# A change to a kernel

A Trainium2 kernel in raw Bass. Each change is traced through the code before it is run; then its result is given, and at the end why.

## The inputs

From the reference program:

~~~python
D_MODEL = 1024
BATCH = 1
SEQ = 256
DEPTH = 2
MEM_LEN = 256
HEAD_DIM = 64
N_SELF_HEADS = 12
N_KV_HEADS_SWA = 3
N_CROSS_HEADS = 4
SWA_WINDOW = 128
BLOCK = 128
ROPE_THETA = 10000.0
D_FF = 3584
N_EXPERTS = 8
TOP_K = 2
RMS_EPS = 1e-6
N_MIXERS = 2
MAX_START = 4096
SELF_W = N_SELF_HEADS * HEAD_DIM
KV_W_SWA = N_KV_HEADS_SWA * HEAD_DIM
CROSS_W = N_CROSS_HEADS * HEAD_DIM
IN_W_SWA = SELF_W + 2 * KV_W_SWA + CROSS_W
IN_W_SB = 3 * SELF_W + CROSS_W
MIX_W = SELF_W + CROSS_W
kernel_name = "hybrid_swa_stickbreak_memx_moe"
_drawn_inputs = setup_inputs
def setup_inputs(seed: int = 0) -> dict:
    key = jax.random.key(seed)
    ks = jax.random.split(key, 32)
    f32 = jnp.float32
    def nrm(k, shape, fan_in):
        return jax.random.normal(k, shape, f32) * (fan_in ** -0.5)
    def gain(k):
        return 1.0 + 0.05 * jax.random.normal(k, (D_MODEL,), f32)
    x = jax.random.normal(ks[0], (BATCH, SEQ, D_MODEL), f32)
    mem = jax.random.normal(ks[1], (BATCH, MEM_LEN, D_MODEL), f32)
    start = jax.random.randint(ks[2], (BATCH, 1), 0, MAX_START, dtype=jnp.int32)
    positions = start + jnp.arange(SEQ, dtype=jnp.int32)[None, :]
    return {
        "x": x,
        "mem": mem,
        "positions": positions,
        "l0_attn_pre_g": gain(ks[3]),
        "l0_mem_g": gain(ks[4]),
        "l0_w_in": nrm(ks[5], (D_MODEL, IN_W_SWA), D_MODEL),
        "l0_w_mem_kv": nrm(ks[6], (D_MODEL, 2 * CROSS_W), D_MODEL),
        "l0_sinks": 0.5 * jax.random.normal(ks[7], (N_SELF_HEADS,), f32),
        "l0_w_out": nrm(ks[8], (MIX_W, D_MODEL), MIX_W),
        "l0_attn_post_g": gain(ks[9]),
        "l0_ffn_pre_g": gain(ks[10]),
        "l0_w_gate": nrm(ks[11], (D_MODEL, D_FF), D_MODEL),
        "l0_w_up": nrm(ks[12], (D_MODEL, D_FF), D_MODEL),
        "l0_w_down": nrm(ks[13], (D_FF, D_MODEL), D_FF),
        "l0_ffn_post_g": gain(ks[14]),
        "l1_attn_pre_g": gain(ks[15]),
        "l1_mem_g": gain(ks[16]),
        "l1_w_in": nrm(ks[17], (D_MODEL, IN_W_SB), D_MODEL),
        "l1_w_mem_kv": nrm(ks[18], (D_MODEL, 2 * CROSS_W), D_MODEL),
        "l1_w_out": nrm(ks[19], (MIX_W, D_MODEL), MIX_W),
        "l1_attn_post_g": gain(ks[20]),
        "l1_ffn_pre_g": gain(ks[21]),
        "l1_w_router": nrm(ks[22], (D_MODEL, N_EXPERTS), D_MODEL),
        "l1_w_gate": nrm(ks[23], (N_EXPERTS, D_MODEL, D_FF), D_MODEL),
        "l1_w_up": nrm(ks[24], (N_EXPERTS, D_MODEL, D_FF), D_MODEL),
        "l1_w_down": nrm(ks[25], (N_EXPERTS, D_FF, D_MODEL), D_FF),
        "l1_ffn_post_g": gain(ks[26]),
    }
def setup_inputs(seed=0):
    import zlib
    import numpy as np
    out = dict(_drawn_inputs(seed))
    spreads = {}
    factors = {'l1_mem_g': 8.0}
    for name, (base, spread) in spreads.items():
        noise = np.random.default_rng([zlib.crc32(name.encode()), seed]).standard_normal(out[name].shape)
        drawn = base * np.exp(spread * noise) if base else spread * noise
        out[name] = __import__('jax').numpy.asarray(drawn.astype(out[name].dtype))
    for name, factor in factors.items():
        out[name] = (out[name] * factor).astype(out[name].dtype)
    return out
~~~

## The kernel

This version passes the check below. Parts that the changes do not touch are left out, as marked.

~~~python
from contextlib import ExitStack
import concourse.bass as bass
from concourse import mybir
P = 128
D = 1024
KD = D // P
S = 256
NT = S // P
HD = 64
NH = 12
NKV = 3
NC = 4
# ... lines 13 to 18 left out
NE = 8
CAP = 96
# ... lines 21 to 53 left out
U32 = mybir.dt.uint32
NORMS = ["l0_mem_g", "l0_attn_pre_g", "l0_attn_post_g", "l0_ffn_pre_g", "l1_mem_g", "l0_ffn_post_g",
         "l1_attn_pre_g", "l1_attn_post_g", "l1_ffn_pre_g", "l1_ffn_post_g"]
MEM0, PRE0, POST0, FPRE0, MEM1, FPOST0, PRE1, POST1, FPRE1, FPOST1 = range(len(NORMS))
NORM_ORDER = [(MEM0, 0), (MEM0, 1), (PRE0, 0), (PRE0, 1), (POST0, 0), (FPRE0, 0), (POST0, 1), (FPRE0, 1),
# ... lines 59 to 64 stand in the diff
PAIR_BEFORE = {p: PAIRS[n - 2] for n, p in enumerate(PAIRS) if n >= 2}
MIX1 = (6, 4)
STORES = (((0, D),), ((0, D // 2), (D // 2, D)))
G = 32
NGRP = CAP // G
# ... lines 70 to 73 left out
class Banks:
# ... lines 75 to 77 left out
        self.at = {}
# ... lines 79 to 81 left out
        self.at[label] = (bank, n + 1)
        return self.drained[bank], n
    def full(self, label):
        bank, n = self.at[label]
        return self.filled[bank], n
    def empty(self, label):
        bank, n = self.at[label]
        return self.drained[bank], n
    def full_sem(self, label):
        return self.filled[self.at[label][0]]
    def empty_sem(self, label):
        return self.drained[self.at[label][0]]
def trunk(nc, t):
    with ExitStack() as ctx:
        def sb(name, shape, dt=F32):
            return ctx.enter_context(nc.sbuf_tensor(name, shape, dt))
        def sem(name):
            return ctx.enter_context(nc.semaphore(name))
# ... lines 100 to 108 left out
        hres = sb("hres", [P, NT, D])
# ... lines 110 to 112 left out
        xn = sb("xn", [P, NT, D])
        reg_a = sb("reg_a", [P, 2 * D])
        reg_b = sb("reg_b", [P, 2 * D])
        with ExitStack() as low:
            mixT = low.enter_context(nc.sbuf_tensor("mixT", [P, KD, S], F32))
        mixT_r = sb("mixT_r", [P, KD, S], F32R)
        gains = sb("gains", [P, NG, D])
        with ExitStack() as low:
            work = low.enter_context(nc.sbuf_tensor("work", [P, 5632], F32))
        sb("work_below", [P, 5632])
        ident = sb("ident", [P, P])
# ... lines 124 to 127 left out
        iota_s = sb("iota_s", [P, P])
        iota_i = work[:, 0:P].bitcast(I32)
        before = work[:, P:2 * P]
# ... lines 131 to 138 left out
        sinks = sb("sinks", [P, NH])
        nsinks = sb("nsinks", [P, NH])
        mhalf = sb("mhalf", [P, 1])
# ... lines 142 to 154 stand in the diff
        mask2 = sb("mask2", [P, NT, 2, NE])
        chosen = sb("chosen", [P, NT, NE])
# ... lines 157 to 159 left out
        rank = sb("rank", [P, NT, NE])
# ... lines 161 to 181 left out
        psum = ctx.enter_context(nc.psum_tensor("psum", [P, 8, 512], F32))
        memT = reg_a[:, :].rearrange("p (k s) -> p k s", k=KD)
        xT = reg_b[:, :].rearrange("p (k s) -> p k s", k=KD)
# ... lines 185 to 209 left out
        picked = picked_flat.rearrange("p (g k s) -> p g k s", g=NGRP, k=KD)
# ... lines 211 to 214 left out
        pick = work[:, 2560:2816].rearrange("p (t s) -> p t s", t=NT)
# ... lines 216 to 220 left out
        pickT = mixT_r[:, 0:3, :].rearrange("p n (t s) -> p n t s", t=NT)
        LAST_SLOTS = ((0, 0, CAP, 0), (0, CAP, P, 0), (1, 0, 2 * G, G), (1, 2 * G, P, G))
# ... lines 223 to 229 stand in the diff
        ys = nc.dram_tensor("ys", (SLOTS + P, D), F32, kind="Internal").ap()
        table = nc.dram_tensor("table", (NJ * P, 4), I32, kind="Internal").ap()
# ... lines 232 to 239 left out
        def bank(b, lo=0, hi=512):
            return psum[:, b, lo:hi]
# ... lines 242 to 249 left out
        small_in = sem("small_in")
        gain_row_in, ones_ok = [sem(f"gain_row{i}_in") for i in range(2)], sem("ones_ok")
        row_hi, row_lo = sem("row_hi"), sem("row_lo")
        gain_in = [sem(f"gain{i}_in") for i in range(NG)]
        consts, ident_ok = sem("consts"), sem("ident_ok")
        summed, rstd_ok, scaled, added = sem("summed"), sem("rstd_ok"), sem("scaled"), sem("added")
        act_chain, dve_chain, pool_chain = sem("act_chain"), sem("dve_chain"), sem("pool_chain")
        angles, sines = sem("angles"), sem("sines")
        roped = sem("roped")
        max_ok, norm_ok = sem("max_ok"), sem("norm_ok")
# ... lines 260 to 273 stand in the diff
        zeros_ok, cleared, pick_last_ok = sem("zeros_ok"), sem("cleared"), sem("pick_last_ok")
        parts_in = [sem(f"parts{tt}_in") for tt in range(NT)]
        whole_in = [sem(f"whole{tt}_in") for tt in range(NT)]
        end_squared, end_gained = sem("end_squared"), sem("end_gained")
# ... lines 278 to 283 left out
        bk = Banks(filled, drained)
# ... lines 285 to 306 left out
        for kind, b, half in pieces:
# ... lines 308 to 353 left out
        cut1_free = {}
# ... lines 355 to 381 left out
        def _(pe):
# ... lines 383 to 396 left out
            def begin(label, b):
                s, n = bk.fill(label, b)
                if n > 0:
                    pe.wait_ge(s, n)
            def end(ins, label):
# ... lines 402 to 408 stand in the diff
                        for c in range(4):
                            k = 4 * hf + c
                            ins = pe.transpose(bank(banks[2 * tt + hf], c * P, (c + 1) * P),
                                               src[:, tt, k * P:(k + 1) * P], ident[:, :])
                        end(ins, label)
            def turned(tag, tt=None):
                for u in range(NT):
                    if tt in (None, u):
                        for hf in range(2):
                            pe.wait_ge(*bk.empty((tag, u, hf)))
            def memory_kv(layer, srcT, banks):
# ... lines 420 to 422 left out
                for half in range(2):
                    w.landed(half)
                    for tt in range(NT):
                        pe.wait_ge(*bk.empty(("mem0T", tt, half)))
# ... lines 427 to 496 left out
            def scores(u, layer, i, tt, q, k, keys):
                lo, hi = keys
                masked = layer == 0 and i < NKV
                K = hi - lo
# ... lines 501 to 802 left out
            def drained_all(*labels):
                for label in labels:
                    pe.wait_ge(*bk.empty(label))
# ... lines 806 to 809 left out
            drained_all(("qcT", 1), ("kmT", 1), ("vm", 1))
# ... lines 811 to 816 left out
            drained_all(("q", 2), ("k", 2))
# ... lines 818 to 827 left out
            drained_all(("v1b", 0), ("v1b", 1))
            stick_weigh(4, 4)
            stick_weigh(5, 5)
            drained_all(("q", 0), ("k", 0))
# ... lines 832 to 836 left out
            drained_all(("v1a", 0), ("v1a", 1))
            stick_weigh(0, 4)
            stick_weigh(1, 5)
            drained_all(("q", 1), ("k", 1))
            stick_scores(2)
            stick_scores(3)
            def mix_part1(tt, hf, ks):
                label = ("mix", 1, tt, hf)
                if tt == 0 and ks[0] == 0:
                    begin(label, MIX1[tt] + hf)
                for k in ks:
                    if k < 6 or hf == 0:
                        i, c = 10 + 2 * (k // 4) + hf, k % 4
                    else:
                        i, c = CUT1 - 1, k % 2
                    wait_cut1(i)
                    w = cut1_at(i, 2 if i >= CUT1 - 2 else 4)
                    ins = thrice(bank(MIX1[tt] + hf), mix1(k, slice(tt * P, (tt + 1) * P)),
                                 [y[:, c, :] for y in w], k == (0, 4)[tt], k == 3)
# ... lines 856 to 868 stand in the diff
            mix_part1(0, 0, (4, 5, 6, 7))
            ins = mix_part1(1, 0, (4, 5, 6, 7))
            ins.then_inc(used, 1)
            n_used[0] += 1
            cut1_free[12] = (used, n_used[0])
# ... lines 874 to 885 left out
            for hf in range(2):
                mix_part1(1, hf, (0, 1))
            mix_late(1)
            def keep_running(n):
                pe.wait_ge(drained[1], bk.count[1])
# ... lines 891 to 925 stand in the diff
            pe.matmul(bank(5, 0, NE), before_b[:, :], chosen_b[:, 0, :], start=True, stop=True)
            pe.matmul(bank(5, NE, 2 * NE), ones_b[:, :], chosen_b[:, 0, :], start=True, stop=False)
            pe.matmul(bank(5, NE, 2 * NE), before_b[:, :], chosen_b[:, 1, :], start=False, stop=True)
            pe.matmul(bank(5, 2 * NE, 3 * NE), ones_b[:, :], chosen_b[:, 0, :], start=True, stop=False)
            ins = pe.matmul(bank(5, 2 * NE, 3 * NE), ones_b[:, :], chosen_b[:, 1, :], start=False, stop=True)
            end(ins, ("rank",))
# ... lines 932 to 943 stand in the diff
                pe.wait_ge(drained[b], bk.count[b])
            def expert_job(j, last, second_half=None):
# ... lines 946 to 1030 left out
        def _(act):
# ... lines 1032 to 1036 left out
            def copy(label, out, src, scale=None):
                act.wait_ge(*bk.full(label))
                act.activation(out, src, ACT.Copy, scale=1.0 if scale is None else scale)\
                    .then_inc(bk.empty_sem(label), 1)
            def square_sum(norm, tt, out, src):
                act.activation(out, src, ACT.Square, accum_out=ssq[:, norm, tt:tt + 1]).then_inc(summed, 1)
# ... lines 1043 to 1047 left out
            def exps(u, i, layer, nk):
                K = nk * P
# ... lines 1050 to 1055 left out
                for b in range(2):
                    for s2 in range(2):
                        h = 2 * s2 + b
                        ins = act.activation(probs[:, u % 2, b, s2, 0:K], bank(2 * (u % 2) + b, s2 * K, (s2 + 1) * K),
                                             ACT.Exp, scale=SCALE, bias=nmax[:, u, h:h + 1],
                                             accum_out=psum_e[:, u, h:h + 1])
# ... lines 1062 to 1157 left out
            def pre_norm(norm, tt, n_added):
                act.wait_ge(added, n_added + tt + 1)
                square_sum(norm, tt, (spare if norm == FPRE1 else xn)[:, tt, :], hres[:, tt, :])
# ... lines 1161 to 1217 left out
            def soft_high_in(p):
                for b in range(2):
                    act.wait_ge(*bk.empty(("z", p, b)))
                    act.activation(soft_hi[:, p % 2, b], soft[:, p % 2, b], ACT.Copy).then_inc(soft_high, 1)
            def stick_exp(p):
                for b in range(2):
                    act.wait_ge(*bk.full(("zc", p, b)))
                if p in PAIR_BEFORE:
                    act.wait_ge(*bk.full(("os", PAIR_BEFORE[p])))
                for b in range(2):
                    ins = act.activation(stick[:, p % 2, b, :], bank(2 * (p % 2) + b, 0, 384), ACT.Exp)
                    ins.then_inc(bk.empty_sem(("zc", p, b)), 1)
# ... lines 1230 to 1274 left out
            cut_high1st(14)
            stick_exp(2)
# ... lines 1277 to 1314 stand in the diff
                def gate(blk):
                    w = FB_E[blk] // QUAD
# ... lines 1317 to 1319 left out
                    act.activation(act_e[:, 0:NGRP * w].rearrange("p (g c) -> p g c", g=NGRP),
                                   psum[:, 0:NGRP, 0:w], ACT.Silu).then_inc(gate_out, 1)
                gate(0)
                gate(1)
                if last:
# ... lines 1325 to 1333 left out
                    for tt in range(NT):
                        act.wait_ge(whole_in[tt], 16)
                        act.activation(psum[:, 2 + 2 * tt:4 + 2 * tt, :].rearrange("p a b -> p (a b)"), part0[:, tt, :],
                                       ACT.Copy).then_inc(below_ok, 1)
# ... lines 1338 to 1348 left out
                act.activation(y_sb[0:G, 512:1024], psum[3 * G:4 * G, 6, :], ACT.Copy).then_inc(y_low_ok, 1)
                act.activation(y_sb[0:CAP, 0:512], psum[0:CAP, 6, :], ACT.Copy,
                               scale=gate_of[0:CAP, bass.ds(j, 1)]).then_inc(y_out, 1)
# ... lines 1352 to 1358 left out
            for tt in range(NT):
                act.wait_ge(back_full, tt + 1)
                for hf in range(2):
                    if hf == 1:
                        act.wait_ge(end_gained, 2 * tt + 1)
                    act.activation(spare[:, tt, hf * 512:(hf + 1) * 512], bank(2 + 2 * tt + hf), ACT.Square,
                                   scale=D ** -0.5, accum_out=ssq2[:, tt, hf:hf + 1]).then_inc(end_squared, 1)
        @block.vector
        def _(dve):
# ... lines 1368 to 1372 left out
            def copy(label, out, src, scale=None):
                dve.wait_ge(*bk.full(label))
                ins = dve.tensor_copy(out, src) if scale is None else \
                    dve.tensor_scalar(out, src, scale, None, ALU.mult)
                ins.then_inc(bk.empty_sem(label), 1)
            def inverse_rms(norm, tt):
                dve.wait_ge(rstd_ok, NORM_COUNT[norm, tt])
            def gain_here(norm, tt):
                if tt == 0:
                    dve.wait_ge(gain_in[norm % NG], 16 * (norm // NG))
            def scale_rows(norm, tt, out, src):
                gain_here(norm, tt)
                inverse_rms(norm, tt)
# ... lines 1386 to 1392 stand in the diff
                    copy(label, dst[:, 4:8, tt * P:(tt + 1) * P],
# ... lines 1394 to 1400 stand in the diff
            def post_norm(norm, tt, labels, out):
                at = bk.at[labels + (tt, 0)][0]
                gain_here(norm, tt)
                dve.wait_ge(summed, NORM_COUNT[norm, tt])
                add_normed(norm, tt, out, psum[:, at:at + 2, :].rearrange("p a b -> p (a b)"))
                for hf in range(2):
                    dve.sem_inc(bk.empty_sem(labels + (tt, hf)), 1)
            def pre_norm(norm, tt, src):
                scale_rows(norm, tt, xn[:, tt, :], src[:, tt, :])
            def row_max(u, layer, i, tt, nk):
                K = nk * P
                for b in range(2):
                    dve.wait_ge(*bk.full(("s", u, b)))
                src = psum[:, 2 * (u % 2):2 * (u % 2) + 2, 0:2 * K].rearrange("p b (h k) -> p b h k", h=2)
# ... lines 1415 to 1420 left out
                else:
                    dve.tensor_scalar(nmax[:, u, :], nmax[:, u, :], -SCALE, None, ALU.mult).then_inc(max_ok, 1)
            def normalise(u, layer, i, nk):
                for b in range(2):
                    dve.wait_ge(*bk.empty(("s", u, b)))
# ... lines 1426 to 1450 left out
            def lower_part(label, out, src, high):
                n_part[0] += 1
                dve.wait_ge(part_hi, n_part[0])
                dve.tensor_tensor(out, src, high.bitcast(F32), ALU.subtract).then_inc(bk.empty_sem(label), 1)
            def cut_rest(m, n, count):
                dve.wait_ge(hi_ok, count)
                dve.tensor_tensor(w_lo[:, m % CUT, :], raw[:, n % RAW, :],
                                  w_hi[:, m % CUT, :].bitcast(F32), ALU.subtract).then_inc(lo_ok, 1)
# ... lines 1459 to 1464 left out
            def cut_rest_in(i):
                dve.wait_ge(hi_ok, i + 1)
                hi, lo = cut0_parts(i)
                dve.tensor_tensor(lo, cut0_raw(i), hi.bitcast(F32), ALU.subtract).then_inc(lo_ok, 1)
            def scale_first(norm, src):
                b = bk.at["gain", norm, 0][0]
                for hf in range(2):
                    dve.wait_ge(*bk.full(("gain", norm, hf)))
                for tt in range(NT):
                    inverse_rms(norm, tt)
# ... lines 1475 to 1481 stand in the diff
            dve.tensor_tensor(row_parts[1], gains[0:1, PRE0, :], row_parts[0].bitcast(F32), ALU.subtract)\
                .then_inc(row_lo, 1)
            scale_first(MEM0, memb)
            drain_turned("mem0T", memT)
            scale_first(PRE0, hres)
# ... lines 1487 to 1490 left out
            cut_rest_in(2)
            dve.wait_ge(small_in, 16 * 3)
# ... lines 1493 to 1498 stand in the diff
            a, n = rope_s[:, 0, :, :], rope_s[:, 1, :, :]
            link(dve.tensor_scalar(n, a, 1.0 / TWO_PI, ROUND, ALU.mult, ALU.add))
            link(dve.tensor_scalar(n, n, -ROUND, None, ALU.add))
            for part in (TP1, TP2, TP3):
                link(dve.scalar_tensor_tensor(out=a, in0=n, scalar=-part, in1=a, op0=ALU.mult, op1=ALU.add))
# ... lines 1504 to 1513 left out
            for n, (tag, tt) in enumerate(ROPE):
# ... lines 1515 to 1520 left out
                dve.wait_ge(*bk.full(label))
# ... lines 1522 to 1528 left out
                ins.then_inc(bk.empty_sem(label), 1)
                dve.wait_ge(*bk.empty(label))
                if tag == "b":
                    dve.wait_ge(*bk.full(("qT", "a", tt)))
# ... lines 1533 to 1593 left out
            def softplus(p):
                x = soft[:, p % 2, :, :]
                dve.wait_ge(soft_a, PAIR_COUNT[p])
                for b in range(2):
                    dve.scalar_tensor_tensor(out=x[:, b, :], in0=bank(2 * (p % 2) + b, 0, 384), scalar=0.0,
                                             in1=x[:, b, :], op0=ALU.max, op1=ALU.add)\
                        .then_inc(bk.empty_sem(("z", p, b)), 1)
# ... lines 1601 to 1649 left out
            soft_low_in(2)
            soft_low_in(3)
            cut_rest1st(13)
# ... lines 1653 to 1685 stand in the diff
                link(dve.max(top_v[:, tt, :], logits))
                dve.max_index(top_i[:, tt, :], top_v[:, tt, :], logits).then_inc(bk.empty_sem(("logits", tt)), 1)
            dve.wait_ge(*bk.empty(("logits", 0)))
            dve.wait_ge(*bk.empty(("logits", 1)))
# ... lines 1690 to 1695 left out
            dve.wait_ge(*bk.full(("rank",)))
            dve.scalar_tensor_tensor(out=rank[:, :, :], in0=bank(5, 0, NT * NE).rearrange("p (t e) -> p t e", t=NT),
                                     scalar=1.0, in1=chosen[:, :, :], op0=ALU.add, op1=ALU.mult)\
# ... lines 1699 to 1710 stand in the diff
            dve.wait_ge(*bk.empty(("rank",)))
            link(dve.tensor_scalar(slot_of[:, :, :], rank[:, :, :], -1.0, None, ALU.add))
            link(dve.tensor_scalar(over[:, 1, :], over[:, 0, :], float(CAP), None, ALU.is_gt))
            link(dve.scalar_tensor_tensor(out=over[:, 3, :], in0=over[:, 0, :], scalar=float(2 * CAP),
                                          in1=over[:, 1, :], op0=ALU.is_gt, op1=ALU.add))
            link(dve.tensor_tensor_scan(over[:, 2, :], ones[:, 0:NE], over[:, 3, :], 0.0, ALU.mult, ALU.add))
            for c in range(2):
                dve.tensor_scalar(job_f[:, MAX_OVER + c:MAX_OVER + c + 1], over[:, 2, NE - 1:NE], float(NE - c), None,
                                  ALU.add)
            link(dve.tensor_tensor(over_sel[:, :, :], over[:, 2, :].unsqueeze(1).to_broadcast((P, MAX_OVER, NE)),
# ... lines 1721 to 1728 stand in the diff
            link(dve.reciprocal(gate2[:, :, 2:3], gate2[:, :, 2:3]))
            link(dve.tensor_tensor(gate2[:, :, 3:4], gate2[:, :, 1:2], gate2[:, :, 2:3], ALU.mult))
            dve.tensor_copy(entry[:, :, :, 2:3].bitcast(F32), gate2[:, :, 2:4].unsqueeze(3))
            dve.wait_ge(slots_ok, 1)
            for tt in range(NT):
                for c in range(2):
                    ins = dve.scalar_tensor_tensor(out=junk8[:, 0:NE], in0=slot_of[:, tt, :], scalar=1.0,
                                                   in1=mask2[:, tt, c, :], op0=ALU.mult, op1=ALU.mult,
# ... lines 1737 to 1742 stand in the diff
                    x = hid_e[:, 0:NGRP * w]
                    if blk == 1:
# ... lines 1745 to 1747 left out
                    dve.tensor_tensor(x.rearrange("p (g c r) -> p g c r", g=NGRP, r=G),
                                      act_e[:, 0:NGRP * w].rearrange("p (g r c) -> p g c r", g=NGRP, r=G),
                                      psum[:, NGRP:2 * NGRP, 0:w].rearrange("p g (r c) -> p g c r", r=G),
                                      ALU.mult).then_inc(up_out, 1)
# ... lines 1752 to 1755 left out
                if not last:
                    dve.wait_ge(rows_in, 16 * NGRP * j + 16 * NGRP)
# ... lines 1758 to 1781 left out
                dve.tensor_scalar(y_sb[0:CAP, 512:1024], y_sb[0:CAP, 512:1024], gate_of[0:CAP, bass.ds(j, 1)], None,
                                  ALU.mult).then_inc(y_rows, 1)
# ... lines 1784 to 1791 left out
            def end_gain(tt, hf):
                if hf == 1:
                    dve.wait_ge(back_full, tt + 1)
                else:
                    dve.wait_ge(end_squared, 2 * tt + 1)
                cs = slice(hf * 512, (hf + 1) * 512)
                dve.tensor_tensor(part1[:, tt, cs], bank(2 + 2 * tt + hf), gains[:, FPOST1 % NG, cs], ALU.mult)\
                    .then_inc(end_gained, 1)
            def end_rows(tt):
                inverse_rms(FPOST1, tt)
                dve.wait_ge(end_gained, 2 * tt + 2)
                for lo, hi in STORES[tt]:
                    dve.scalar_tensor_tensor(out=hres[:, tt, lo:hi], in0=part1[:, tt, lo:hi],
                                             scalar=rstd[:, FPOST1, tt:tt + 1], in1=hres[:, tt, lo:hi],
                                             op0=ALU.mult, op1=ALU.add).then_inc(added, 1)
# ... lines 1807 to 1812 left out
        def _(pool):
# ... lines 1814 to 1818 left out
            def load_gain(n):
                g = t[NORMS[n]].rearrange("(a d) -> a d", a=1).to_broadcast((P, D))
                pool.dma_start(gains[:, n % NG, :], g).then_inc(gain_in[n % NG], 16)
# ... lines 1822 to 1825 left out
            def inverse_rms(norm, tt):
                x = rstd[:, norm, tt:tt + 1]
                if (norm, tt) in BY_HALVES:
                    n, first, second = BY_HALVES[norm, tt]
                    pool.wait_ge(*first)
                    pool.wait_ge(*second)
                    link(pool.tensor_scalar(x, ssq2[:, n, 0:1], ssq2[:, n, 1:2], EPS, ALU.add, ALU.add))
                    pool.tensor_tensor(x, x, mhalf[:, 0:1], ALU.pow).then_inc(rstd_ok, 1)
                    return
                pool.wait_ge(summed, NORM_COUNT[norm, tt])
# ... lines 1836 to 1842 stand in the diff
            where(ident, 0, ALU.not_equal, 1.0, -1, 1).then_inc(ident_ok, 1)
            for tt in range(NT):
                inverse_rms(MEM0, tt)
# ... lines 1846 to 1874 left out
            def expert_rows():
# ... lines 1876 to 1900 left out
                pool.wait_ge(*bk.full(("pre-gather", 1)))
# ... lines 1902 to 1919 left out
                link(pool.tensor_copy(token_f.unsqueeze(2), table_q[:, :, 0:1]))
                link(pool.tensor_scalar(token_f, token_f, float(QUAD), None, ALU.mult))
                link(pool.tensor_scalar(token_f, token_f, quad, None, ALU.add))
# ... lines 1923 to 1928 stand in the diff
                pool.wait_ge(cleared, 16 * (SLOTS // P))
                with pool.Fori(0, n_jobs - 1) as j:
                    pool.wait_ge(picked_ok, j + 1)
                    pool.tensor_copy(token_q, token_f[:, bass.ds(QUAD * j + QUAD, NGRP)]).then_inc(index_ok, 1)
# ... lines 1933 to 1945 left out
                    pool.indirect_dma_start(
                        out=ys, out_offset=bass.IndirectOffsetOnAxis(ap=give_i[0:CAP, 0:1], axis=0),
                        in_=y_sb[0:CAP, :], in_offset=None).then_inc(moved, 16)
# ... lines 1949 to 1952 left out
            for norm, tt in NORM_ORDER:
                if norm not in (MEM0, PRE0):
                    inverse_rms(norm, tt)
                if (norm, tt) == (PRE0, NT - 1):
                    pool.wait_ge(roped, len(ROPE))
                    for u in range(NT):
                        pool.wait_ge(*bk.full(("qT", "b", u)))
# ... lines 1960 to 1972 stand in the diff
            for tt in range(NT):
                sp.dma_start(memb[:, tt, :], t["mem"][0, tt * P:(tt + 1) * P, :]).then_inc(mem_in[tt], 16)
            def load(n, src):
                _, c, w = src.shape
                sp.dma_start(raw_at(n, c, w), src).then_inc(raw_full[n % RAW], 16)
            def clear_rows():
                sp.wait_ge(zeros_ok, 1)
                for q in range(SLOTS // P):
                    sp.dma_start(ys[q * P:(q + 1) * P, :], zeros).then_inc(cleared, 16)
# ... lines 1982 to 1989 left out
            for tt in range(NT):
                sp.dma_start(hres[:, tt, :], t["x"][0, tt * P:(tt + 1) * P, :]).then_inc(x_in[tt], 16)
            for n, src in enumerate(loads[2:RAW], 2):
                load(n, src)
            with nc.allow_non_contiguous_dma(reason="256 positions and 12 sinks"):
                sp.dma_start(pos_i[:, :], t["positions"].rearrange("a (t p) -> p (a t)", p=P)).then_inc(small_in, 16)
# ... lines 1996 to 2001 stand in the diff
                sp.wait_ge(*free_after[n - RAW])
                load(n, src)
            def expert_load(e, x):
                sp.dma_start(x.dest(), x.source(e)).then_inc(x.landed, 16)
            mixed_last = bk.full(("mix", 1, 1, 1))
            for m, x in enumerate(job_pieces):
                if under[m] >= 0:
                    sp.wait_ge(eaten, under[m] + 1)
                elif x.at + x.width <= RAW * PW:
                    sp.wait_ge(*free_after[PRE - RAW + (x.at + x.width - 1) // PW])
                else:
                    sp.wait_ge(*mixed_last)
                expert_load(0, x)
            with sp.Fori(1, NE) as j:
                for m, x in enumerate(job_pieces):
                    sp.wait_ge(eaten, NJP * j + (under[m] + 1))
                    expert_load(j, x)
            sp.wait_ge(tables_ok, 1)
            n_jobs = sp.value_load(job_i[0:1, MAX_OVER:MAX_OVER + 1], min_val=NE, max_val=MAX_JOBS)
            with sp.If(n_jobs > NE):
                with sp.Fori(NE, n_jobs) as j:
                    e = sp.value_load(job_i[0:1, bass.ds(j - NE, 1)], min_val=0, max_val=NE - 1)
                    for m, x in enumerate(job_pieces):
                        sp.wait_ge(eaten, NJP * j + (under[m] + 1))
                        expert_load(e, x)
            sp.wait_ge(moved, 16 * (n_jobs - 1) + TABLED)
            for tt in range(NT):
                sp.dma_start(part0[:, tt, :], ys[tt * P:(tt + 1) * P, :]).then_inc(parts_in[tt], 16)
            n_stored = 0
            for tt in range(NT):
                for lo, hi in STORES[tt]:
                    n_stored += 1
                    sp.wait_ge(added, 6 + n_stored)
                    sp.dma_start(t["out"][0, tt * P:(tt + 1) * P, lo:hi], hres[:, tt, lo:hi]).then_inc(stored, 16)
            sp.wait_ge(stored, 16 * n_stored)
# ... lines 2037 to 2054 left out
~~~

## The check

Each version is built for the chip and then run in the instruction-level simulator with its race detector on. The run must end, and the outputs must be finite and agree with the reference within bounds. A version can fail by a data race, a semaphore race, a deadlock, NaN or inf, wrong values, a read of memory that it has not written, or a refusal by the build. The simulator fills memory that was never written with NaN and refuses most reads of bytes that still belong to an earlier tile. The race detector takes semaphore waits and drains, with what follows from them, as order. Queue order serves between TensorE's matmuls and transposes, except in the row-tile case below; on another engine it does not order a compute instruction's write after an earlier compute instruction's read, whatever the distance. It also counts as data races, when nothing orders them, two engines on one PSUM bank and 32-partition quadrant, reads included; two matmuls from different row tiles of one tiling mode into one bank and quadrant; and two Pool instructions in which different Q7 cores both read or both write the same 16 partitions, the cores being counted from each operand's start partition. A wait on an engine's compute instruction covers its earlier compute instructions. Most reads of SBUF or PSUM bytes last written under another tensor's name are refused, padding included.

## Change 1, to the kernel above

~~~diff
--- before.py
+++ after.py
@@ -59,6 +59,7 @@
               (MEM1, 0), (MEM1, 1), (FPOST0, 0), (PRE1, 0), (FPOST0, 1), (PRE1, 1),
               (POST1, 0), (FPRE1, 0), (POST1, 1), (FPRE1, 1), (FPOST1, 0), (FPOST1, 1)]
 NORM_COUNT = {x: n + 1 for n, x in enumerate(NORM_ORDER)}
+SCALED_COUNT = {x: n + 1 for n, x in enumerate(y for y in NORM_ORDER if y[0] != FPRE1)}
 NG = 2
 PAIRS = (4, 5, 0, 1, 2, 3)
 PAIR_COUNT = {p: n + 1 for n, p in enumerate(PAIRS)}
@@ -142,13 +143,15 @@
         halfpi = sb("halfpi", [P, 1])
         ssq = sb("ssq", [P, len(NORMS), NT])
         rstd = sb("rstd", [P, len(NORMS), NT])
-        ssq2 = sb("ssq2", [P, 3, 2])
+        ssq2 = sb("ssq2", [P, 4, 2])
         NU = 2 * (NKV + 1) * NT
         nmax = sb("nmax", [P, NU, 4])
         psum_e = sb("psum_e", [P, NU, 4])
         esink = sb("esink", [P, NU, 4])
         recip = sb("recip", [P, NU, 4])
         wr = sb("wr", [P, KD, NE])
+        wr_gain = sb("wr_gain", [P, KD])
+        row_gain = sb("row_gain", [P, KD])
         top_v = sb("top_v", [P, NT, 8])
         top_i = sb("top_i", [P, NT, 8], U32)
         gate2 = sb("gate2", [P, NT, 4])
@@ -223,7 +226,6 @@
         zeros = xn[:, 0, :]
         y_sb = work[:, 4096:5120]
         part0, part1 = xn, memb
-        rows = mixT[:, :, :].rearrange("p (t a) s -> p t (a s)", t=NT)
         spare = reg_a[:, :].rearrange("p (t d) -> p t d", t=NT)
         xs = nc.dram_tensor("xs", (S, D), F32, kind="Internal").ap()
         xs_q = xs.rearrange("s (j m) -> (s j) m", j=QUAD)
@@ -260,14 +262,16 @@
         soft_a, soft_b, soft_high = sem("soft_a"), sem("soft_b"), sem("soft_high")
         silu_ok = sem("silu_ok")
         ranked = sem("ranked")
-        half_added, half_ok = sem("half_added"), sem("half_ok")
+        half_added = sem("half_added")
         half_gained = sem("half_gained")
         gap_ok, gexp_ok, chosen_ok, tables_ok = sem("gap_ok"), sem("gexp_ok"), sem("chosen_ok"), sem("tables_ok")
         pick_ok = sem("pick_ok")
         silu1_ok = sem("silu1_ok")
         stored = sem("stored")
         slots_ok = sem("slots_ok")
-        rows_ok, gap_raw, scaled_rows = sem("rows_ok"), sem("gap_raw"), sem("scaled_rows")
+        gap_raw, scaled_rows = sem("gap_raw"), sem("scaled_rows")
+        half_squared, whole_squared, wr_ok = sem("half_squared"), sem("whole_squared"), sem("wr_ok")
+        gains_in = sem("gains_in")
         rows_out, blank_ok, entries_ok = sem("rows_out"), sem("blank_ok"), sem("entries_ok")
         moved, table_back, table_ok = sem("moved"), sem("table_back"), sem("table_ok")
         rows_in, index_ok = sem("rows_in"), sem("index_ok")
@@ -402,7 +406,7 @@
                 ins.then_inc(bk.full_sem(label), 1)
             def turn(norm, tag, banks, tiles=range(NT), src=xn):
                 for tt in tiles:
-                    pe.wait_ge(scaled, NORM_COUNT[norm, tt])
+                    pe.wait_ge(scaled, SCALED_COUNT[norm, tt])
                     for hf in range(2):
                         label = (tag, tt, hf)
                         begin(label, banks[2 * tt + hf])
@@ -856,13 +860,10 @@
                 return ins
             drained_all(*[("o", u[0]) for u in UNITS1], ("os", 4), ("os", 5), ("os", 0), ("os", 1))
             def mix_late(tt):
-                for k in (2, 3):
-                    drained_all(("os", k))
-                    for hf in range(2):
-                        ins = mix_part1(tt, hf, (k,))
-                        if k == 3:
-                            end(ins, ("mix", 1, tt, hf))
-                            cut1_free[10 + hf] = bk.full(("mix", 1, tt, hf))
+                drained_all(("os", 2), ("os", 3))
+                for hf in range(2):
+                    end(mix_part1(tt, hf, (2, 3)), ("mix", 1, tt, hf))
+                    cut1_free[10 + hf] = bk.full(("mix", 1, tt, hf))
             begin(("mix", 1, 1, 0), MIX1[1])
             for hf in range(2):
                 mix_part1(0, hf, (0, 1))
@@ -891,35 +892,38 @@
                 for _ in range(n):
                     pe.matmul(bank(1), h_hi[:, 0, 0:P], h_hi[:, 1, :],
                               start=True, stop=True, skip_group_check=True)
-            keep_running(2)
-            pe.wait_ge(small_in, 16 * 3)
-            def router_rows(tt, b):
-                for k in range(KD):
-                    if k % 4 == 0:
-                        pe.wait_ge(*bk.empty(("f1T", tt, k // 4)))
-                    if k == 0:
-                        begin(("logits", tt), b)
+            def router_rows(tt, b, half):
+                pe.wait_ge(*bk.empty(("f1T", tt, half)))
+                if half == 0:
+                    begin(("logits", tt), b)
+                for k in range(4 * half, 4 * half + 4):
                     ins = pe.matmul(bank(b, 0, 12 * NE).rearrange("p (n e) -> p n e", e=NE),
                                     xT[:, k, tt * P:(tt + 1) * P],
                                     wr[:, k, :].unsqueeze(1).to_broadcast((P, 12, NE)),
                                     start=(k == 0), stop=(k == KD - 1))
-                end(ins, ("logits", tt))
-            turn(FPRE1, "f1T", (2, 3), [0])
-            keep_running(5)
-            router_rows(0, 2)
-            keep_running(3)
-            for hf in range(2):
-                if hf == 0:
-                    pe.wait_ge(half_ok, 1)
+                if half == 1:
+                    end(ins, ("logits", tt))
+            def turn_rows(tt, hf, b):
+                if (tt, hf) == (1, 0):
+                    pe.wait_ge(half_added, 1)
                 else:
-                    pe.wait_ge(scaled, NORM_COUNT[FPRE1, 1])
-                label = ("f1T", 1, hf)
-                begin(label, 6 + hf)
+                    pe.wait_ge(added, 5 + tt)
+                label = ("f1T", tt, hf)
+                begin(label, b)
                 for c in range(4):
                     k = 4 * hf + c
-                    ins = pe.transpose(bank(6 + hf, c * P, (c + 1) * P), xn[:, 1, k * P:(k + 1) * P], ident[:, :])
+                    ins = pe.transpose(bank(b, c * P, (c + 1) * P), hres[:, tt, k * P:(k + 1) * P], ident[:, :])
                 end(ins, label)
-            router_rows(1, 0)
+            for hf in range(2):
+                turn_rows(0, hf, 2 + hf)
+            keep_running(3)
+            pe.wait_ge(wr_ok, 1)
+            router_rows(0, 2, 0)
+            turn_rows(1, 0, 6)
+            turn_rows(1, 1, 7)
+            router_rows(0, 2, 1)
+            router_rows(1, 0, 0)
+            router_rows(1, 0, 1)
             keep_running(4)
             pe.wait_ge(chosen_ok, 1)
             begin(("rank",), 5)
@@ -932,12 +936,12 @@
             keep_running(3)
             pe.wait_ge(pick_ok, 1)
             for hf in range(2):
-                pe.wait_ge(rows_ok, 2 * NT - 1 + hf)
                 begin(("pre-gather", hf), 4 + hf)
                 for c in range(4):
                     k = 4 * hf + c
                     for tt in range(NT):
-                        ins = pe.matmul(bank(4 + hf, c * CAP, (c + 1) * CAP), rows[:, tt, k * P:(k + 1) * P],
+                        ins = pe.matmul(bank(4 + hf, c * CAP, (c + 1) * CAP),
+                                        hres[:, tt, :].rearrange("p (m c) -> p c m", c=KD)[:, k, :],
                                         pick[:, tt, 0:CAP], start=(tt == 0), stop=(tt == NT - 1))
                 end(ins, ("pre-gather", hf))
             for b in (0, 1, 2, 3, 4, 6, 7):
@@ -1277,38 +1281,34 @@
             stick_exp(3)
             stick_out(2)
             stick_out(3)
-            def drain_rows(tt):
-                for hf in range(2):
-                    label = ("f1T", tt, hf)
-                    copy(label, xT[:, 4 * hf:4 * hf + 4, tt * P:(tt + 1) * P],
-                         bank(bk.at[label][0]).rearrange("p (c s) -> p c s", c=4))
+            def drain_rows(tt, hf):
+                label = ("f1T", tt, hf)
+                copy(label, xT[:, 4 * hf:4 * hf + 4, tt * P:(tt + 1) * P],
+                     bank(bk.at[label][0]).rearrange("p (c s) -> p c s", c=4))
+            def square_half(n, tt, hf, src, ok):
+                cs = slice(hf * 512, (hf + 1) * 512)
+                act.activation(spare[:, tt, cs], src, ACT.Square, scale=D ** -0.5,
+                               accum_out=ssq2[:, n, hf:hf + 1]).then_inc(ok, 1)
             post_norm(POST1, 0, ("mix", 1), spare)
             pre_norm(FPRE1, 0, 4)
-            def lay_out_rows(tt, hf):
-                act.wait_ge(rstd_ok, NORM_COUNT[FPRE1, tt])
-                cs = slice(hf * KD // 2, (hf + 1) * KD // 2)
-                act.activation(rows[:, tt, :].rearrange("p (c m) -> p c m", c=KD)[:, cs, :],
-                               xn[:, tt, :].rearrange("p (m c) -> p c m", c=KD)[:, cs, :], ACT.Copy,
-                               scale=rstd[:, FPRE1, tt:tt + 1]).then_inc(rows_ok, 1)
-            at = bk.at["mix", 1, 1, 0][0]
             for hf in range(2):
                 act.wait_ge(*bk.full(("mix", 1, 1, hf)))
-            square_sum(POST1, 1, spare[:, 1, :], psum[:, at:at + 2, :].rearrange("p a b -> p (a b)"))
-            drain_rows(0)
-            lay_out_rows(0, 0)
-            pre_norm(FPRE1, 1, 4)
-            drain_rows(1)
-            lay_out_rows(0, 1)
-            lay_out_rows(1, 0)
-            lay_out_rows(1, 1)
-            for tt in range(NT):
-                act.wait_ge(rows_ok, 2 * NT)
-                act.activation(xn[:, tt, :], xn[:, tt, :], ACT.Copy, scale=rstd[:, FPRE1, tt:tt + 1])\
-                    .then_inc(scaled_rows, 1)
+                square_half(2, 1, hf, bank(bk.at["mix", 1, 1, hf][0]), half_squared)
+            drain_rows(0, 1)
+            drain_rows(1, 0)
+            for hf in range(2):
+                act.wait_ge(half_squared, hf + 1)
+                act.wait_ge(*((half_added, 1) if hf == 0 else (added, 6)))
+                square_half(3, 1, hf, hres[:, 1, hf * 512:(hf + 1) * 512], whole_squared)
             act.wait_ge(gap_ok, 1)
             act.activation(gate2[:, :, 1:2], gate2[:, :, 0:1], ACT.Exp).then_inc(gexp_ok, 1)
-            copy(("pre-gather", 0), picked.rearrange("p g k s -> p k g s")[:, 0:4],
-                 bank(4, 0, 4 * CAP).rearrange("p (k g s) -> p k g s", k=4, g=NGRP))
+            act.wait_ge(*bk.full(("pre-gather", 0)))
+            for k in range(4):
+                ins = act.activation(picked[:, :, k, :],
+                                     bank(4, k * CAP, (k + 1) * CAP).rearrange("p (g s) -> p g s", g=NGRP),
+                                     ACT.Copy, scale=row_gain[:, k:k + 1])
+            ins.then_inc(bk.empty_sem(("pre-gather", 0)), 1)
+            act.wait_ge(*bk.empty(("pre-gather", 0)))
             act.sem_inc(picked_ok, 1)
             act.sem_inc(y_out, 1)
             def expert_job(j, last):
@@ -1386,7 +1386,7 @@
                 ins = dve.scalar_tensor_tensor(out=out, in0=src, scalar=rstd[:, norm, tt:tt + 1],
                                                in1=gains[:, norm % NG, :], op0=ALU.mult, op1=ALU.mult)
                 ins.then_inc(scaled, 1)
-                dve.wait_ge(scaled, NORM_COUNT[norm, tt])
+                dve.wait_ge(scaled, SCALED_COUNT[norm, tt])
             def drain_turned(tag, dst, tiles=range(NT)):
                 for tt in tiles:
                     label = (tag, tt, 1)
@@ -1394,7 +1394,7 @@
                          bank(bk.at[label][0]).rearrange("p (c s) -> p c s", c=4))
             def add_normed(norm, tt, out, src):
                 dve.tensor_tensor(out[:, tt, :], src, gains[:, norm % NG, :], ALU.mult).then_inc(scaled, 1)
-                dve.wait_ge(scaled, NORM_COUNT[norm, tt])
+                dve.wait_ge(scaled, SCALED_COUNT[norm, tt])
                 inverse_rms(norm, tt)
                 dve.scalar_tensor_tensor(out=hres[:, tt, :], in0=out[:, tt, :], scalar=rstd[:, norm, tt:tt + 1],
                                          in1=hres[:, tt, :], op0=ALU.mult, op1=ALU.add).then_inc(added, 1)
@@ -1475,7 +1475,7 @@
                     dve.scalar_tensor_tensor(out=xn[:, tt, :], in0=src[:, tt, :], scalar=rstd[:, norm, tt:tt + 1],
                                              in1=psum[:, b:b + 2, :].rearrange("p a b -> p (a b)"), op0=ALU.mult,
                                              op1=ALU.mult).then_inc(scaled, 1)
-                dve.wait_ge(scaled, NORM_COUNT[norm, NT - 1])
+                dve.wait_ge(scaled, SCALED_COUNT[norm, NT - 1])
                 for hf in range(2):
                     dve.sem_inc(bk.empty_sem(("gain", norm, hf)), 1)
             dve.wait_ge(row_hi, 2)
@@ -1493,6 +1493,9 @@
             dve.wait_ge(consts, 1)
             link(dve.tensor_copy(pos_f[:, :], pos_i[:, :]))
             dve.tensor_scalar(nsinks[:, :], sinks[:, :], -1.0, None, ALU.mult)
+            dve.wait_ge(gains_in, 16 * 2)
+            dve.tensor_tensor(wr[:, :, :], wr[:, :, :], wr_gain[:, :].unsqueeze(2).to_broadcast((P, KD, NE)), ALU.mult)\
+                .then_inc(wr_ok, 1)
             for tt in range(NT):
                 ins = dve.tensor_scalar(rope_s[:, 0, tt, :], invf[:, :], pos_f[:, tt:tt + 1], None, ALU.mult)
             link(ins)
@@ -1653,33 +1656,27 @@
             cut_rest1st(14)
             stick_low(2)
             stick_low(3)
-            def gain_rows(norm, tt, n_added):
-                gain_here(norm, tt)
-                dve.wait_ge(added, n_added + tt + 1)
-                dve.tensor_tensor(xn[:, tt, :], hres[:, tt, :], gains[:, norm % NG, :], ALU.mult).then_inc(scaled, 1)
-                dve.wait_ge(scaled, NORM_COUNT[norm, tt])
+            def drain_rows(tt, hf):
+                label = ("f1T", tt, hf)
+                copy(label, xT[:, 4 * hf:4 * hf + 4, tt * P:(tt + 1) * P],
+                     bank(bk.at[label][0]).rearrange("p (c s) -> p c s", c=4))
             post_norm(POST1, 0, ("mix", 1), xn)
-            gain_rows(FPRE1, 0, 4)
-            at = bk.at["mix", 1, 1, 0][0]
-            dve.wait_ge(summed, NORM_COUNT[POST1, 1])
-            for hf, ok in enumerate((half_gained, scaled)):
-                cs = slice(hf * D // 2, (hf + 1) * D // 2)
-                dve.tensor_tensor(xn[:, 1, cs], psum[:, at + hf, :], gains[:, POST1 % NG, cs], ALU.mult).then_inc(ok, 1)
+            halves = [slice(hf * D // 2, (hf + 1) * D // 2) for hf in range(2)]
+            for hf, (cs, ok) in enumerate(zip(halves, (half_gained, scaled))):
+                dve.wait_ge(*bk.full(("mix", 1, 1, hf)))
+                dve.tensor_tensor(xn[:, 1, cs], bank(bk.at["mix", 1, 1, hf][0]), gains[:, POST1 % NG, cs], ALU.mult)\
+                    .then_inc(ok, 1)
+            drain_rows(0, 0)
             dve.wait_ge(half_gained, 1)
             inverse_rms(POST1, 1)
-            halves = [slice(hf * D // 2, (hf + 1) * D // 2) for hf in range(2)]
             for hf, cs in enumerate(halves):
                 if hf == 1:
-                    dve.wait_ge(scaled, NORM_COUNT[POST1, 1])
+                    dve.wait_ge(scaled, SCALED_COUNT[POST1, 1])
                 dve.sem_inc(bk.empty_sem(("mix", 1, 1, hf)), 1)
                 dve.scalar_tensor_tensor(out=hres[:, 1, cs], in0=xn[:, 1, cs], scalar=rstd[:, POST1, 1:2],
                                          in1=hres[:, 1, cs], op0=ALU.mult, op1=ALU.add)\
                     .then_inc(half_added if hf == 0 else added, 1)
-            for hf, cs in enumerate(halves):
-                dve.wait_ge(*((half_added, 1) if hf == 0 else (added, 6)))
-                dve.tensor_tensor(xn[:, 1, cs], hres[:, 1, cs], gains[:, FPRE1 % NG, cs], ALU.mult)\
-                    .then_inc(half_ok if hf == 0 else scaled, 1)
-            dve.wait_ge(scaled, NORM_COUNT[FPRE1, 1])
+            drain_rows(1, 1)
             for tt in range(NT):
                 dve.wait_ge(*bk.full(("logits", tt)))
                 logits = bank(bk.at["logits", tt][0], 0, NE)
@@ -1699,12 +1696,12 @@
                 .then_inc(ranked, 1)
             dve.wait_ge(ranked, 1)
             for tt in range(NT):
-                ins = dve.tensor_scalar(pick[:, tt, :], iota_s[:, :], rank[:, tt, 0:1], -1.0, ALU.subtract,
-                                        ALU.is_equal)
+                inverse_rms(FPRE1, tt)
+                ins = dve.tensor_scalar(pick[:, tt, 0:CAP], iota_s[:, 1:CAP + 1], rank[:, tt, 0:1],
+                                        rstd[:, FPRE1, tt:tt + 1], ALU.is_equal, ALU.mult)
             ins.then_inc(pick_ok, 1)
             dve.tensor_copy(over[:, 0, :], bank(5, 2 * NE, 3 * NE)).then_inc(bk.empty_sem(("rank",)), 1)
             dve.tensor_tensor(gate2[:, :, 0:1], top_v[:, :, 1:2], top_v[:, :, 0:1], ALU.subtract).then_inc(gap_raw, 1)
-            inverse_rms(FPRE1, NT - 1)
             dve.wait_ge(gap_raw, 1)
             dve.tensor_tensor(gate2[:, :, 0:1], gate2[:, :, 0:1], rstd[:, FPRE1, :].unsqueeze(2), ALU.mult)\
                 .then_inc(gap_ok, 1)
@@ -1721,8 +1718,11 @@
                                    iota_s[:, 0:MAX_OVER].unsqueeze(2).to_broadcast((P, MAX_OVER, NE)), ALU.is_le))
             link(dve.tensor_reduce(job_f[:, 0:MAX_OVER], over_sel[:, :, :], AX.X, ALU.add))
             dve.tensor_copy(job_i[:, :], job_f[:, :]).then_inc(tables_ok, 1)
-            copy(("pre-gather", 1), picked.rearrange("p g k s -> p k g s")[:, 4:8],
-                 bank(5, 0, 4 * CAP).rearrange("p (k g s) -> p k g s", k=4, g=NGRP))
+            dve.wait_ge(*bk.full(("pre-gather", 1)))
+            dve.tensor_tensor(picked.rearrange("p g k s -> p k g s")[:, 4:8],
+                              bank(5, 0, 4 * CAP).rearrange("p (k g s) -> p k g s", k=4, g=NGRP),
+                              row_gain[:, 4:8].unsqueeze(2).unsqueeze(3).to_broadcast((P, 4, NGRP, G)), ALU.mult)\
+                .then_inc(bk.empty_sem(("pre-gather", 1)), 1)
             dve.sem_inc(y_mid, 1)
             dve.wait_ge(gexp_ok, 1)
             link(dve.tensor_scalar(gate2[:, :, 2:3], gate2[:, :, 1:2], 1.0, None, ALU.add))
@@ -1737,6 +1737,11 @@
                                                    accum_out=row_f[:, tt, c:c + 1])
                     link(ins)
             dve.tensor_copy(row_i[:, :, :], row_f[:, :, :]).then_inc(entries_ok, 1)
+            gain_here(FPRE1, 0)
+            for tt in range(NT):
+                dve.scalar_tensor_tensor(out=xn[:, tt, :], in0=hres[:, tt, :], scalar=rstd[:, FPRE1, tt:tt + 1],
+                                         in1=gains[:, FPRE1 % NG, :], op0=ALU.mult, op1=ALU.mult)\
+                    .then_inc(scaled_rows, 1)
             def expert_job(j, last):
                 def hidden(blk):
                     w = FB_E[blk] // QUAD
@@ -1836,7 +1841,9 @@
                 link(pool.tensor_scalar(x, ssq[:, norm, tt:tt + 1], 1.0 / D, EPS, ALU.mult, ALU.add))
                 pool.tensor_tensor(x, x, mhalf[:, 0:1], ALU.pow).then_inc(rstd_ok, 1)
             BY_HALVES = {(FPOST1, 0): (0, (end_squared, 1), (end_squared, 2)),
-                         (FPOST1, 1): (1, (end_squared, 3), (end_squared, 4))}
+                         (FPOST1, 1): (1, (end_squared, 3), (end_squared, 4)),
+                         (POST1, 1): (2, (half_squared, 1), (half_squared, 2)),
+                         (FPRE1, 1): (3, (whole_squared, 1), (whole_squared, 2))}
             pool.memset(ones[:, :], 1.0).then_inc(ones_ok, 1)
             pool.memset(mhalf[:, :], -0.5)
             link(pool.memset(ident[:, :], 0.0))
@@ -1923,6 +1930,10 @@
                 pool.tensor_copy(goal_of[:, :].unsqueeze(2), table_in[:, :, 1:2])
                 link(pool.tensor_copy(gate_of[:, :].unsqueeze(2), table_in[:, :, 2:3].bitcast(F32)))
                 pool.sem_inc(table_ok, 1)
+                for u in range(NT):
+                    pool.wait_ge(scaled_rows, u + 1)
+                    pool.dma_start(xs[u * P:(u + 1) * P, :], xn[:, u, :]).then_inc(rows_out, 16)
+                load_gain(POST1 + NG)
                 pool.wait_ge(rows_out, 16 * NT)
                 pool.wait_ge(tables_ok, 1)
                 n_jobs = pool.value_load(job_i[0:1, MAX_OVER:MAX_OVER + 1], min_val=NE, max_val=MAX_JOBS)
@@ -1960,13 +1971,9 @@
                     pool.memset(zeros, 0.0).then_inc(zeros_ok, 1)
                     load_gain(MEM0 + NG)
                 if tt == NT - 1 and norm + NG < len(NORMS) and norm not in (MEM0, POST1):
-                    pool.wait_ge(scaled, NORM_COUNT[norm, tt])
+                    pool.wait_ge(scaled, SCALED_COUNT[norm, tt])
                     load_gain(norm + NG)
                 if (norm, tt) == (FPRE1, NT - 1):
-                    for u in range(NT):
-                        pool.wait_ge(scaled_rows, u + 1)
-                        pool.dma_start(xs[u * P:(u + 1) * P, :], xn[:, u, :]).then_inc(rows_out, 16)
-                    load_gain(POST1 + NG)
                     expert_rows()
         @block.sync
         def _(sp):
@@ -1996,6 +2003,8 @@
                 sp.dma_start(sinks[:, :], t["l0_sinks"].rearrange("(a h) -> a h", a=1).to_broadcast((P, NH)))\
                     .then_inc(small_in, 16)
                 sp.dma_start(wr[:, :, :], t["l1_w_router"].rearrange("(k p) e -> p k e", p=P)).then_inc(small_in, 16)
+                sp.dma_start(row_gain[:, :], t[NORMS[FPRE1]].rearrange("(p k) -> p k", k=KD)).then_inc(gains_in, 16)
+                sp.dma_start(wr_gain[:, :], t[NORMS[FPRE1]].rearrange("(k p) -> p k", p=P)).then_inc(gains_in, 16)
             for n, src in enumerate(loads[RAW:], RAW):
                 if n == FFN0 + 2:
                     clear_rows()
~~~

### Trace

1. The hunks in order.
- `SCALED_COUNT` is new: `NORM_ORDER` without FPRE1.
- `ssq2` grows to four rows; `wr_gain` and `row_gain` [P, 8] are new.
- The view `rows` goes.
- Semaphores `half_ok` and `rows_ok` go; `half_squared`, `whole_squared`, `wr_ok` and `gains_in` arrive.
- PE: `turn` counts by `SCALED_COUNT`; `mix_late` merges k 2 and 3; the router is split in halves with transposes of `hres` into banks 2, 3, 6, 7; pre-gather reads `hres`.
- ACT: row draining, `square_half` twice, the scaled pre-gather copy; `lay_out_rows` and the `xn` scaling go.
- DVE: the `wr` multiply, the POST1 tile 1 block, `pick`, the pre-gather multiply, the late `xn` rows.
- Pool: two `BY_HALVES` entries; the `xs` stores move into `expert_rows`.
- SP: two gain loads.

2. `SCALED_COUNT`. Which increments of `scaled` remain? FPRE1 lost both (`gain_rows` and the half loop are removed; the late rows increment `scaled_rows`). In order: eight up to (FPRE0, 1), MEM1 to 10, FPOST0/PRE1 to 14, (POST1, 0) is 15 and (POST1, 1) is 16. The DVE block increments `half_gained` for the first half and `scaled` for the second, so 16 is met once by the second half. The counts agree.

3. `summed`. (POST1, 1) and (FPRE1, 1) no longer increment it. Values 15 and 16 come from (POST1, 0) and (FPRE1, 0), whose `NORM_COUNT` are 15 and 16. No later printed wait asks more: 17 and 18 are now in `BY_HALVES`, and FPOST1 already was. Pool waits `half_squared` 1 and 2, then `whole_squared` 1 and 2, each raised only by ACT in order. `ssq2` rows 2 and 3 exist. `rstd_ok` is still raised in `NORM_ORDER` order. Closed by `ssq2 = sb("ssq2", [P, 4, 2])`.

4. The new POST1 tile 1 reads. The removed DVE line `dve.wait_ge(summed, NORM_COUNT[POST1, 1])` used to follow ACT's `square_sum(POST1, 1, ...)` over the same PSUM. What stands in its place? MIX1 = (6, 4), so `("mix", 1, 1, hf)` lies in bank 4 + hf.
ACT does `act.wait_ge(*bk.full(("mix", 1, 1, hf)))`, then `square_half(2, 1, hf, bank(...), half_squared)`, an ACTIVATE that reads bank 4, then bank 5, on all 128 partitions.
DVE does `dve.wait_ge(*bk.full(("mix", 1, 1, hf)))`, then `dve.tensor_tensor(xn[:, 1, cs], bank(...), gains..., ALU.mult)`, reading bank 4, then bank 5, on all 128 partitions.
Both start on the same PE completion.

5. Does anything order these two readers indirectly? First trip, hf = 0.
DVE before it: `post_norm(POST1, 0, ...)` waits on `summed` 15 and `rstd_ok` 15, both stemming from ACT's earlier square of tile 0; nothing after that.
ACT before it: `pre_norm(FPRE1, 0, 4)` waits on `added` 5, DVE's last instruction of tile 0. So each engine knows only that the other finished tile 0. DVE's wait on `half_squared` comes only through `inverse_rms(POST1, 1)`, which stands after both multiplies and `drain_rows(0, 0)`. ACT's first wait on DVE work of tile 1 is `half_added` 1, after its squares.
PE does not order them either: `mix_late(1)` ends hf 0 and hf 1 without awaiting a reader. Second trip, hf = 1: the same for bank 5.
So ACT and DVE reads of banks 4 and 5, quadrants 0 to 3, are unordered. The Trainium skill's PSUM page states that ScalarE read against VectorE read of one bank and quadrant raises a collision, with wrong data. The check counts it as a data race, reads included. The tail of the same kernel shows the alternation elsewhere: `end_gain` waits on `end_squared` and ACT waits on `end_gained`.

6. Could timing keep them apart? After `added` 5, ACT first squares `hres` tile 0, about a microsecond, while DVE may already read bank 4. If the matmuls end late, both engines are released by the same semaphore together. No semaphore carries an order in either case. The suspicion stands.

7. The release of banks 4 and 5. DVE raises `bk.empty_sem(("mix", 1, 1, hf))` after `inverse_rms(POST1, 1)`, which needs both squares, and hf 1 after `scaled` 16; hf 0 after `half_gained` 1. Refills cannot overrun a reader.

8. `turn_rows`. Tile 0 waits on `added` 5, tile 1 on `half_added` 1 and `added` 6; these are the writers of `hres`. Banks 2 and 3 are drained by DVE and ACT separately (`drain_rows(0, 0)` and `drain_rows(0, 1)`), so those two engines use different banks. Logits of tile 0 refill bank 2 after `bk.empty(("f1T", 0, 0))`. Tile 1 halves are likewise split, bank 6 to ACT and 7 to DVE. No cycle appears: DVE's `drain_rows(0, 0)` precedes its half adds, and PE turns tile 0 before needing `half_added`.

9. `wr_ok`: DVE waits `gains_in` 32 for both gain DMAs and then multiplies `wr` in place; the `small_in` 48 wait stands before it, so `wr` has landed. The bytes of `wr_gain[p, k]` are gain k·128 + p, matching `wr`.

10. `pick`: the old test was iota − rank = −1; the new is `iota_s[:, 1:97]` = rank, the same slots, scaled by `rstd`. The pre-gather takes `hres` columns m·8 + k, and `row_gain[p, k]` is gain p·8 + k: values agree. Other uses of `pick` columns 96 to 127, if any, are in left-out lines.

11. The ACT squares of `spare[:, 1]` are repeated after `half_squared` waits, so the rewrite is ordered. The late `xn` writes follow logits that depend on `added` 6, hence on the last reads of `xn`. Pool stores follow `scaled_rows`, and `load_gain(POST1 + NG)` lands on the slot of POST1, whose last read precedes `added` 6.

12. Weighing. One fault stands: ACT and DVE both read PSUM banks 4 and 5 after the same `full` wait, unordered on every schedule, because the `summed` wait was removed and nothing replaced it. Counts, values and the queue waits otherwise hold in the printed lines. The forecast is that the race detector reports a PSUM bank conflict between `square_half(2, 1, hf, ...)` and the DVE multiply of the mix tile.

Verdict before the run: it fails with a data race (chance of passing: 7 in 100).

### Result

The version failed with a data race.

~~~text
PsumBankConflict: PSUM bank conflict (core 0): Activation READ(psum) and the earlier DVE READ(psum) both use PSUM bank 4, partitions 0-31, and nothing orders them: the earlier instruction is DVE instruction #299 and engine Activation is only synchronized with DVE instructions through #298.
Prior Instruction I-9253 : DVE TensorTensor wait:S[bank4_filled]>=33 out=[dt.float32@xn_set+1024:[[2048, 128], [1, 512]]] in=[dt.float32@psum_set+2048:[[4096, 128], [1, 512]], dt.float32@gains_set+1024:[[2048, 128], [1, 512]]] op=AluOpType.mult  update:S[half_gained]++1
Current Instruction I-8443 : ACT Activation wait:S[bank4_filled]>=33 out=[dt.float32@reg_a_set+1024:[[2048, 128], [1, 512]], dt.float32@ssq2_set+4:[[8, 128], [1, 1]]] in=[dt.float32@psum_set+2048:[[4096, 128], [1, 512]], 0, 0.03125, 0] func=ActivationFunctionType.Square  update:S[half_squared]++1
~~~

## Trying a fix

Steps 4 and 5 found this fault. I-9253 is the DVE multiply that raises `half_gained`; I-8443 is the ACT square that raises `half_squared`. Both wait for `bank4_filled` 33 and read bank 4 at `psum_set+2048`. Bank 5 has the same slip. A repair must order each pair.

~~~diff
--- before.py
+++ after.py
@@ -1665,4 +1665,5 @@
             for hf, (cs, ok) in enumerate(zip(halves, (half_gained, scaled))):
                 dve.wait_ge(*bk.full(("mix", 1, 1, hf)))
+                dve.wait_ge(half_squared, hf + 1)
                 dve.tensor_tensor(xn[:, 1, cs], bank(bk.at["mix", 1, 1, hf][0]), gains[:, POST1 % NG, cs], ALU.mult)\
                     .then_inc(ok, 1)
~~~

Each DVE multiply now follows the ACT square of its own bank, 4 then 5, and the halves still overlap. ACT needs only `added` 5 and the two matmul completions before its squares, so no cycle arises, and no count changes. The remaining risk is a second fault that this one hid: `pick` columns 96 to 127 are no longer written here, and left-out lines may read them or rely on unscaled values. Chance of passing: 77 in 100.

The patched version passed the check.

The pass confirms that `dve.wait_ge(half_squared, hf + 1)` closes the conflict and that no further fault shows in the checker; no chip ran the patched version. It cures the fault: each multiply follows ACT's square of its own half. Given up is the freedom of a multiply to start before that square. The `full` wait before it is now implied, since ACT waited for the same fill. The forecast's doubt about `pick` columns 96 to 127 was a guess at left-out lines.

## Why change 1 failed

The deciding rule comes from the task's check and the Trainium skill's PSUM page: two engines on one bank and 32-partition quadrant, reads included, need an order between them. Before the change, `dve.wait_ge(summed, NORM_COUNT[POST1, 1])` held both multiplies back until ACT's `square_sum(POST1, 1, ...)` had read both banks. On a chip, overlapping reads would raise the collision error and mostly return wrong data. No chip run of this version is shown.

The trace in hindsight. Steps 4 and 5 decided it and hold: the removed `summed` wait, both readers released by the same `full`, and `inverse_rms(POST1, 1)` standing too late. The message names only bank 4; bank 5 follows from the code, and the repair orders both, so no run tested bank 5 alone. Step 10 left any uses of `pick` columns 96 to 127 to left-out lines. The patched version keeps every other line of the change, so its pass bears also on the `SCALED_COUNT`, `hres` transposes, `pick`, gains and late `xn` rows of steps 2 and 8 to 11, for the checker only. The trace named no second fault, and none showed.

To carry over. When a change replaces a wait on another engine's finished read with a wait on the bank being filled, check whether that other engine also reads the bank: two readers on different engines that touch the same PSUM bank and 32-partition quadrant need an order between themselves.
